# A change to a kernel

A Trainium2 kernel in raw Bass. Each change is traced through the code before it is run; then its result is given, and at the end why.

## The inputs

From the reference program:

~~~python
D_MODEL = 1024
BATCH = 1
SEQ = 256
DEPTH = 1
N_HEADS_ATTN = 8
HEAD_DIM = 64
ATTN_WIDTH = N_HEADS_ATTN * HEAD_DIM
MOBA_BLOCK = 256
MOBA_TOPK = 3
Q_CHUNK = 32
ROPE_THETA = 500000.0
ROT_DIM = HEAD_DIM // 4
CONV_WIDTH = 512
CONV_K = 3
N_BRANCH = 2
IN_COLS = 3 * ATTN_WIDTH + 3 * CONV_WIDTH + N_BRANCH * D_MODEL
N_GROUPS = 4
EXPERTS_PER_GROUP = 8
N_EXPERTS = N_GROUPS * EXPERTS_PER_GROUP
TOPK_IN_GROUP = 2
D_EXPERT = 512
MOE_BLOCK = 128
N_MOD = 6
EPS = 1e-6
PLE_DIM = 256
HG_HEADS = 4
HG_DK = 128
HG_DV = 128
HG_KW = HG_HEADS * HG_DK
HG_VW = HG_HEADS * HG_DV
HG_CHUNK = 64
FOX_HEADS = 8
FOX_DH = 64
FOX_W = FOX_HEADS * FOX_DH
FOX_BLOCK = 128
D_FF = ((-(-8 * D_MODEL // 3) + 255) // 256) * 256
OFF_HG_Q = 0
OFF_HG_F = OFF_HG_Q + HG_KW
OFF_HG_I = OFF_HG_F + HG_KW
OFF_HG_G = OFF_HG_I + HG_VW
OFF_FOX_Q = OFF_HG_G + HG_VW
OFF_FOX_K = OFF_FOX_Q + FOX_W
OFF_FOX_V = OFF_FOX_K + FOX_W
OFF_FOX_F = OFF_FOX_V + FOX_W
OFF_GATE = OFF_FOX_F + FOX_HEADS
def setup_inputs(seed=0):
    out = dict(first_inputs(seed))
    for name, value in second_inputs(seed + 1).items():
        if name != "x":
            out[name + "_2"] = value
    return out
def setup_inputs(seed=0):
    import zlib
    import numpy as np
    out = dict(_drawn_inputs(seed))
    spreads = {}
    factors = {'g_norm1': 4.88,
     'g_norm2': 12.185,
     'g_q': 38.724,
     'g_k': 33.949,
     'conv_b': 37.905,
     'b_rg': 200.0,
     'b_re': 64.0,
     'norm_mix_g_2': 5.412,
     'hg_lb_logits_2': 8.0,
     'hg_onorm_g_2': 31.927,
     'fox_q_norm_g_2': 168.137,
     'fox_k_norm_g_2': 184.277,
     'norm_ffn_g_2': 23.02,
     'norm_ple_g_2': 200.0,
     'p_2': 10.075,
     'w_ple_gate_2': 21.269,
     'w_ple_proj_2': 10.056,
     'fox_f_bias_2': 7.11}
    for name, (base, spread) in spreads.items():
        noise = np.random.default_rng([zlib.crc32(name.encode()), seed]).standard_normal(out[name].shape)
        drawn = base * np.exp(spread * noise) if base else spread * noise
        out[name] = __import__('jax').numpy.asarray(drawn.astype(out[name].dtype))
    for name, factor in factors.items():
        out[name] = (out[name] * factor).astype(out[name].dtype)
    return out
~~~

## The kernel

This version passes the check below. Parts that the changes do not touch are left out, as marked.

~~~python
from contextlib import ExitStack
import concourse.bass as bass
from concourse import mybir
import numpy as np
F32 = mybir.dt.float32
I32 = mybir.dt.int32
F32R = mybir.dt.float32r
ALU = mybir.AluOpType
ACT = mybir.ActivationFunctionType
AX = mybir.AxisListType
P = 128
D = 1024
KD = D // P
T = 256
TT = T // P
HEADS = 8
DH = 64
# ... lines 18 to 23 left out
EXPERTS = GROUPS * PER_GROUP
ROUTES = GROUPS + EXPERTS
PAIRS = EXPERTS // 2
# ... lines 27 to 32 left out
HG = 4
EPS = 1e-6
SCALE = DH ** -0.5
BIG = 1e30
COL = 512
SLOTS = 6
SLOT = KD * COL
LEVELS = [64, 32, 16, 8, 4, 2, 1]
SC = 3 * P
C_IDENT = 0
C_ONES = C_IDENT + P
# ... lines 44 to 46 left out
C_CAUSAL = C_SIN + TT * HALF
C_BEFORE = C_CAUSAL + SC
C_UPTO = C_BEFORE + P
C_LEVEL = C_UPTO + P
C_IOTA = C_LEVEL + len(LEVELS) * P
C_ALL = C_IOTA + CAP
# ... lines 53 to 60 left out
def constant_table():
# ... lines 62 to 65 left out
    causal = np.where(i[None, :] <= i[:, None], 0.0, -BIG)
# ... lines 67 to 76 left out
    for table, at in ((np.cos(angle), C_COS), (np.sin(angle), C_SIN)):
        c[:, at:at + TT * HALF] = table.reshape(TT, P, HALF).transpose(1, 0, 2).reshape(P, TT * HALF)
    return c
class Rotation:
    def __init__(self, psum, first, count, order, done, free, released, uncounted=()):
        self.psum, self.first, self.count, self.done, self.free = psum, first, count, done, free
        self.index = {name: n for n, name in enumerate(order)}
# ... lines 84 to 97 left out
    def claim(self, pe, name):
        assert self.index[name] == self.claimed, (name, self.order[self.claimed])
        self.claimed += 1
        if self.index[name] >= self.count:
            pe.wait_ge(*self.released[self.order[self.index[name] - self.count]])
        return self.bank(name)
    def ready(self, engine, name):
        engine.wait_ge(self.done, self.done_at[name])
        return self.bank(name)
# ... lines 107 to 109 left out
def two_blocks(nc, A, consts, out):
    with ExitStack() as ctx:
# ... lines 112 to 117 left out
        def sem(name):
            if name not in sems:
                sems[name] = ctx.enter_context(nc.semaphore(name))
            return sems[name]
        ps = ctx.enter_context(nc.psum_tensor("ps", [P, 8, 512], F32))
        ring = sb("ring", [P, SLOTS, SLOT])
        cst = sb("cst", [P, C_ALL])
# ... lines 125 to 135 left out
        sp = sb("sp", [P, 4, SC])
        pT = sb("pT", [P, 2, SC])
        acc = sb("acc", [P, 2, COL])
# ... lines 139 to 144 left out
        fz = sb("fz", [P, 4, TT * HEADS])
# ... lines 146 to 168 left out
        ident = cst[:, C_IDENT:C_IDENT + P]
        ones = cst[:, C_ONES:C_ONES + P]
        causal = cst[:, C_CAUSAL:C_CAUSAL + SC]
        before = cst[:, C_BEFORE:C_BEFORE + P]
        upto = cst[:, C_UPTO:C_UPTO + P]
# ... lines 174 to 176 left out
        SECOND = {"": 0, "_b": 1}
        def pc(name, at=0, n=None):
            a = PARAM_AT[name] + at
            return pcol[:, a:a + (dict(PARAM_ROWS)[name] if n is None else n)]
        def part(at, tiles):
            return arena[:, at * T:(at + tiles) * T]
# ... lines 183 to 187 left out
        qT = part(12, 4).rearrange("p (c t) -> p c t", t=T)
        kT = part(16, 4).rearrange("p (c t) -> p c t", t=T)
# ... lines 190 to 195 left out
        pT_flat = flat(pT[:, :, :], "p a b -> p (a b)")
# ... lines 197 to 206 left out
        S = part(0, 1).rearrange("p (t c) -> p t c", t=TT)
# ... lines 208 to 221 left out
        SCRATCH = 2
        khT = xbT
        bT = uT_flat[:, 0:HG * T].rearrange("p (h t) -> p h t", h=HG)
# ... lines 225 to 240 stand in the diff
        act_lead += [flat(twin["ya"][:, :, :, :], "p a c t -> p (a c t)")[:, m * ACTP:(m + 1) * ACTP] for m in range(3)]
        act_rest = [twin["arena"][:, m * ACTP:(m + 1) * ACTP] for m in range(11)]
# ... lines 243 to 254 left out
        UNITS2 = [f"{name}{u}" for name in ("fq", "hf", "hq", "fk", "fv", "hi", "hg") for u in range(2)]
# ... lines 256 to 258 left out
        dense_order += [f"wo{c}{t}" for c, t in WO] + [f"moe{n}" for n in range(4)]
        dense_order += UNITS2 + [f"pa_b{t}{h}" for t, h in TH] + [f"pb_b{t}{h}" for t, h in TH]
# ... lines 261 to 278 stand in the diff
        ADA_ORDER = [0, 1, 2, 3, 6, 7, 8, 9, 4, 5, 10, 11]
        ADA_PE = (0, 1, 2, 3, 4, 5, 10, 11)
# ... lines 281 to 283 left out
        for name in UNITS1:
# ... lines 285 to 290 left out
            if name in ADA_AT:
                small_order.append(f"ada{ADA_AT[name]}")
            if name in ARAW_AT:
                small_order.append(f"araw{ARAW_AT[name]}")
        small_order += ["ada10", "araw11", "ada11", "mt00", "mt01", "mt10", "mt11", "x1t00", "x1t01", "rb",
# ... lines 296 to 303 stand in the diff
        for name in UNITS2:
            if (name, "mid") in ATT2_AT:
                small_order += att2[ATT2_AT[name, "mid"]]
            if name == "fq0":
                small_order.append("fox")
            if name == "fq1":
                small_order.append("rsb")
            if name == "fk0":
# ... lines 312 to 322 stand in the diff
        small_order += ["mt_b00", "mt_b01", "mt_b10", "mt_b11"]
        small_order += [f"xf{t}{h}" for t, h in TH]
        small_order += [f"at{m}" for m in range(FFN_CHUNKS - 2)] + ["ppt", f"at{FFN_CHUNKS - 2}"]
        small_order += [f"pp{t}{h}" for t, h in TH] + [f"at{FFN_CHUNKS - 1}"] + [f"xp{t}{h}" for t, h in TH]
# ... lines 327 to 336 left out
        for tag in ("", "_b"):
            for n in range(4):
                for t in range(TT):
                    dense_released[f"gate{tag}{n}{t}"] = sem("gates_ready"), TT * n + t + 1 + 8 * SECOND[tag]
            for n, (t, h) in enumerate(TH):
                dense_released[f"pa{tag}{t}{h}"] = sem("pa_done"), n + 1 + 4 * SECOND[tag]
                dense_released[f"pb{tag}{t}{h}"] = sem("pb_done"), n + 1 + 4 * SECOND[tag]
# ... lines 344 to 353 left out
        for n, (t, h) in enumerate(TH):
# ... lines 355 to 357 left out
            for tag in ("", "_b"):
                small_released[f"mt{tag}{t}{h}"] = sem("merged_rest"), n + 1 + 4 * SECOND[tag]
            for i, name in enumerate(("xm", "xf", "xp")):
                small_released[f"{name}{t}{h}"] = sem("norm_rest"), TT * KD * i + 4 * n + 4
        for u in range(2):
            small_released[f"ho{u}"] = sem("ho_read"), u + 1
            small_released[f"yt{u}"] = sem("hy_rest"), u + 1
            for tag in ("", "_b"):
                small_released[f"tq{tag}{u}"] = sem("qT_ready"), u + 1 + 2 * SECOND[tag]
                small_released[f"tk{tag}{u}"] = sem("kT_ready"), u + 1 + 2 * SECOND[tag]
# ... lines 368 to 375 left out
                small_released[f"pt{tag}{h}"] = sem("pT_ready"), h + 1 + HEADS * SECOND[tag]
# ... lines 377 to 381 left out
        small = Rotation(ps, 4, 4, small_order, sem("small_done"), [sem(f"small_free{b}") for b in range(4)],
                         small_released)
# ... lines 384 to 387 left out
        def cols(w, at, n=COL):
            return w[:, at:at + n].rearrange("(k p) n -> p k n", p=P)
        def rows_of(w, at=0, n=None):
# ... lines 391 to 412 left out
        def weights(name, slot, loads, unit, size=SLOT):
# ... lines 414 to 466 left out
        DOWN = []
# ... lines 468 to 481 left out
        M = {name: m for m, name in enumerate(split_chunks)}
# ... lines 483 to 493 left out
        def lead_home(m):
# ... lines 495 to 500 left out
            at = 3 if m < 14 else 1
            return at, ring_r[:, at, :]
        def lead_holds(m):
            if m in IN_ARENA:
                return small_after(IN_ARENA[m])
            first = {0: small_after("araw2"), 1: small_after("araw1"), 14: (sem("moe_w3_used"), PAIRS),
# ... lines 507 to 527 left out
        def lead_w(m, at, n=COL):
            return lead_home(m)[1][:, at:at + n]
        def rest_w(m, at, n=COL):
# ... lines 531 to 538 left out
        def _(sp_):
# ... lines 540 to 544 left out
            sp_.dma_start(cst[:, 0:C_FIRST], consts[:, 0:C_FIRST]).then_inc(sem("first_in"), 16)
            load("ada0")
            sp_.dma_start(x[:, :, :], A["x"][0].rearrange("(t p) d -> p t d", p=P)).then_inc(sem("x_in"), 16)
            for name in loads1[1:]:
                load(name)
                if name == "k":
                    sp_.dma_start(cst[:, C_FIRST:], consts[:, C_FIRST:]).then_inc(sem("cst_in"), 16)
# ... lines 552 to 579 left out
        def _(pool):
            nc.gpsimd.memset(uT[:, :, 0:2], 0.0).then_inc(sem("pad_ready"), 1)
            pool.dma_start(br[:, 0:GROUPS], A["b_rg"].to_broadcast([P, GROUPS])).then_inc(sem("route_in"), 16)
            pool.dma_start(br[:, GROUPS:], A["b_re"].to_broadcast([P, EXPERTS])).then_inc(sem("route_in"), 16)
            pool.dma_start(wr[:, :, 0:GROUPS], A["w_rg"][0].rearrange("(k p) n -> p k n", p=P)).then_inc(sem("route_in"), 16)
            pool.dma_start(wr[:, :, GROUPS:], A["w_re"][0].rearrange("(k p) n -> p k n", p=P)).then_inc(sem("route_in"), 16)
            pool.dma_start(wfox[:, :, :], cols(w_in2, 3584, HEADS)).then_inc(sem("fox_in"), 16)
            pool.dma_start(fbias[:, :], A["fox_f_bias_2"].to_broadcast([P, HEADS])).then_inc(sem("fox_in"), 16)
            def rest_weights(m):
                if len(halves(m)) == 2:
                    w, rest, lead = halves(m)[1]
                    pool.wait_ge(sem("w_lead"), lead_done[m + 1])
                    for a in (0, HALF_SLOT // 2):
# ... lines 593 to 615 stand in the diff
                    small.ready(pool, "yt1")
                    pool.dma_start(prows, A["p_2"][0, 0].rearrange("(t p) n -> p t n", p=P)).then_inc(sem("p_in"), 16)
            for m in range(M["pproj"], len(split_chunks)):
                rest_weights(m)
        @block.tensor
        def _(pe):
            mm = nc.tensor.matmul
# ... lines 623 to 626 left out
            def weights_ready(m, at):
                if at < HALF_SLOT:
                    pe.wait_ge(sem("w_rest_a"), m + 1)
                else:
                    pe.wait_ge(sem("w_rest_b"), rest_pool[m] + 1 + (at >= HALF_SLOT + HALF_SLOT // 2))
# ... lines 632 to 642 left out
            def channel_tiles(name, chunk_name, u, h_ready):
                m = M[chunk_name]
                o = dense.claim(pe, name)
                for j in range(2):
                    at = (2 * u + j) * P
# ... lines 648 to 674 left out
            def modulation(c):
                o = small.claim(pe, f"ada{c}")
                if c in ADA_PE:
                    pe.wait_ge(sem("acc_act"), ADA_PE.index(c) + 1)
# ... lines 679 to 691 left out
            def head_transposes(name, row, ready, count):
                pe.wait_ge(sem(ready), count)
                for u in range(2):
                    o = small.claim(pe, f"{name}{u}")
                    for j in range(2):
                        for t in range(TT):
                            c = 2 * u + j
                            last = nc.tensor.transpose(o[:, j * T + t * P:j * T + (t + 1) * P],
                                                       row[:, t, c * P:(c + 1) * P], ident)
                    last.then_inc(small.done, 1)
            def scores(tag, h):
                o = small.claim(pe, f"qk{tag}{h}")
# ... lines 704 to 709 stand in the diff
            def probs_transposes(tag, h):
                o = small.claim(pe, f"pt{tag}{h}")
                pe.wait_ge(sem("probs_ready"), h + 1 + HEADS * SECOND[tag])
# ... lines 713 to 715 left out
            def weighted_values(tag, h):
                o = small.claim(pe, f"pv{tag}{h}")
                pe.wait_ge(sem("pT_ready"), h + 1 + HEADS * SECOND[tag])
                a = DH * (h % 2)
                p = pT[:, h % 2, :]
                mm(o[a:a + DH, 0:P], lhsT=vrow[:, 0, h * DH:(h + 1) * DH], rhs=p[:, 0:P], start=True, stop=True)
                for t in range(TT):
# ... lines 723 to 741 stand in the diff
                    else:
                        weighted_values(tag, h)
            def merged_transposes(tag, t):
                for h in range(2):
                    pe.wait_ge(sem("merged_ready"), 2 * t + h + 1 + 4 * SECOND[tag])
# ... lines 747 to 754 left out
            nc.tensor.transpose(o[:, 0:KD], prow[0:KD, :], ident[0:KD, 0:KD]).then_inc(small.done, 1)
            pe.wait_ge(sem("params_in"), 16 * (len(PARAM_ROWS) - 1))
            o = small.claim(pe, "params")
            nc.tensor.transpose(o[:, 0:PARAM_N], prow[0:PARAM_N, :], ident[0:PARAM_N, 0:PARAM_N]).then_inc(small.done, 1)
# ... lines 759 to 788 left out
            def out_rows(tag, c, t):
                m = M[f"wo{tag}{c}"]
                o = dense.claim(pe, f"wo{tag}{c}{t}")
                for k in range(KD):
                    pe.wait_ge(sem("merged_rest"), 2 * t + k // 4 + 1 + 4 * SECOND[tag])
# ... lines 794 to 868 left out
            def pair_of_experts(i, done, ahead, signal, base):
# ... lines 870 to 888 left out
                for half, Y in enumerate((HA, HB)):
# ... lines 890 to 894 left out
                    last.then_inc(sem(f"moe_ys{half}_done"), 1)
                pe.wait_ge(sem("moe_st_ready"), i + done + 1)
                for half in range(2):
                    pe.wait_ge(sem(f"moe_ys{half}_ready"), i + done + 1)
# ... lines 899 to 934 left out
            def level(name):
                n = level_names.index(name)
# ... lines 937 to 955 stand in the diff
                pe.wait_ge(*rows_ready("hi", 1))
                for t in range(TT):
                    o = small.claim(pe, f"ho{t}")
                    for h in range(HG):
                        into, v = o[:, h * P:(h + 1) * P], irow[:, :, h * P:(h + 1) * P]
# ... lines 961 to 969 left out
            for name in UNITS2:
# ... lines 971 to 973 left out
                else:
                    at = ATT2_AT.get((name, "mid"))
# ... lines 976 to 980 left out
                    token_factors()
                if name == "fk0":
# ... lines 983 to 993 stand in the diff
                if (name, "end") in ATT2_AT:
                    attention_step("_b", att2[ATT2_AT[name, "end"]])
# ... lines 996 to 998 left out
            pe.wait_ge(sem("values_rest"), 2 * HEADS)
# ... lines 1000 to 1045 left out
            def down_tile(f, t):
                c = f // 4
                m, first = M[f"down{c}"], DOWN[c][0]
                for h in range(2):
                    at = (f - first) * D + h * COL
# ... lines 1051 to 1076 left out
        def _(act_):
# ... lines 1078 to 1092 left out
                af(pT[:, h % 2, :], src[:, 0:SC], ACT.Copy).then_inc(sem("pT_ready"), 1)
# ... lines 1094 to 1125 left out
            def norm_leads(name, gain_name, units):
                for t, h in units:
                    src = small.ready(act_, f"{name}{t}{h}")
                    for j in range(4):
                        k = 4 * h + j
                        af(lead_h[:, k, t * P:(t + 1) * P], src[:, j * P:(j + 1) * P], ACT.Identity,
                           scale=pc(gain_name, k, 1)).then_inc(sem("norm_lead"), 1)
# ... lines 1133 to 1153 left out
            def modulation_out(c):
                src = small.ready(act_, f"ada{c}")
                if c in ADA_ROWS:
                    half = c % 2
                    into = (ga1b if c < 6 else ga2b)[:, half * COL:(half + 1) * COL]
# ... lines 1159 to 1176 left out
            for k in range(KD):
                af(lead_h[:, k, :], xnT[:, k, :], ACT.Identity, bias=mod[:, k:k + 1],
                   scale=scale1[:, k:k + 1]).then_inc(sem("h1_lead"), 1)
# ... lines 1180 to 1228 left out
            af(r1[:, 6, :], r1[:, 5, :], ACT.Exp).then_inc(sem("second_exp_ready"), 1)
            def experts(rounds, done, ahead):
                def tokens_out(count):
                    act_.wait_ge(sem("moe_gather0_done"), count)
                    for k in range(4):
                        af(xs[:, k, :], GA[:, k * P:(k + 1) * P], ACT.Identity, scale=scale2[:, k:k + 1],
                           bias=mod[:, 3 * KD + k:3 * KD + k + 1]).then_inc(sem("moe_xs0_ready"), 1)
# ... lines 1236 to 1258 left out
            def decay(n):
                act_.wait_ge(sem("diff_ready"), n + 1)
                af(E[n % 2], E[n % 2], ACT.Exp).then_inc(sem("decay_ready"), 1)
            for unit in UNITS2:
# ... lines 1263 to 1274 left out
                elif name == "hf":
                    if u == 0:
                        act_.wait_ge(sem("fox_abs_ready"), 1)
                        af(fz[:, 2, :], fz[:, 1, :], ACT.Exp, scale=-1.0).then_inc(sem("fox_exp_ready"), 1)
                        act_.wait_ge(sem("fox_exp_ready"), 1)
# ... lines 1280 to 1285 stand in the diff
                        af(QE[0], QE[0], ACT.Ln).then_inc(sem("logf_ready"), 1)
                    act_.wait_ge(sem("hq_scaled"), u + 1)
                    af(two_tiles(QE[1], u), two_tiles(qhT, u), ACT.Tanh, scale=0.5).then_inc(sem("hq_tanh"), 1)
                elif name == "hg":
                    src = dense.ready(act_, unit)
                    af(sg[:, u, :], src, ACT.Tanh, scale=rs[:, 3, u:u + 1]).then_inc(sem("hg_tanh"), 1)
                else:
                    n = int(name[-1])
                    src = dense.ready(act_, unit)
                    af(gates[:, u, n * COL:(n + 1) * COL], src, ACT.Tanh, scale=rs[:, 3, u:u + 1]).then_inc(sem("gates_ready"), 1)
                if unit == "fq1":
                    src = small.ready(act_, "rsb")
                    af(rsb, src[:, 0:T], ACT.Copy).then_inc(sem("rsb_ready"), 1)
# ... lines 1299 to 1318 stand in the diff
                        af(ya_l[:, :, t * P:(t + 1) * P], src.rearrange("p (c t) -> p c t", t=P), ACT.Identity,
                           scale=oghalf[:, 0:1]).then_inc(sem("hy_lead"), 1)
# ... lines 1321 to 1340 left out
            for m in range(FFN_CHUNKS):
                lead_weights(M["ffn0"] + m + 1)
                for t in range(TT):
# ... lines 1344 to 1347 left out
                    af(fsil[t], src[:, 0:T], ACT.Silu, scale=rs[:, 4, t:t + 1]).then_inc(sem("fsil_ready"), 1)
# ... lines 1349 to 1376 left out
        def _(dve):
            v = nc.vector
            chain = [0]
            def link(ins):
                chain[0] += 1
                ins.then_inc(sem("dve_chain"), 1)
                dve.wait_ge(sem("dve_chain"), chain[0])
            def mark(ins):
                chain[0] += 1
                ins.then_inc(sem("dve_chain"), 1)
            def settle():
                dve.wait_ge(sem("dve_chain"), chain[0])
            def release(ins, banks, name):
                ins.then_inc(*banks.freed(name))
                dve.wait_ge(*banks.released[name])
# ... lines 1392 to 1407 left out
            def head_norm(row, n, rope, signal):
# ... lines 1409 to 1423 left out
                t4 = [rtmp[:, i, :].rearrange("p (t h r) -> p t h r", t=TT, h=HEADS) for i in range(4)]
                for dst, a, b in ((0, x1, c4), (1, x2, s4), (2, x2, c4), (3, x1, s4)):
                    mark(v.tensor_tensor(t4[dst], a, b, ALU.mult))
# ... lines 1427 to 1444 stand in the diff
                    else:
                        release(ins, small, f"qk{tag}{h}")
                v.tensor_scalar(aneg[:, h, :], amax[:, h, :], -SCALE, None, ALU.mult).then_inc(sem("max_ready"), 1)
            def normalise(tag, h):
                dve.wait_ge(sem("exp_ready"), 2 * h + 2 + 2 * HEADS * SECOND[tag])
# ... lines 1450 to 1453 left out
            def values_rest(tag, h, y_lead, y_rest):
                src = small.ready(dve, f"pv{tag}{h}")
                dve.wait_ge(sem("values_lead"), h + 1 + HEADS * SECOND[tag])
                a = DH * (h % 2)
                v.tensor_tensor(y_rest[a:a + DH, h // 2, :], src[a:a + DH, 0:T],
                                y_lead[a:a + DH, h // 2, :].bitcast(F32), ALU.subtract).then_inc(sem("values_rest"), 1)
# ... lines 1460 to 1463 left out
            def rest_weights(m):
                w, rest, lead = halves(m)[0]
                dve.wait_ge(sem("w_lead"), lead_done[m] + 1)
                v.tensor_tensor(rest, w, lead.bitcast(F32), ALU.subtract).then_inc(sem("w_rest_a"), 1)
            def gated_a(tag, t, h):
                src = dense.ready(dve, f"pa{tag}{t}{h}")
                dve.wait_ge(sem("gates_ready"), TT * h + t + 1 + 8 * SECOND[tag])
                g = gates[:, t, h * COL:(h + 1) * COL]
                v.scalar_tensor_tensor(g, g, 1.0, src, ALU.add, ALU.mult).then_inc(sem("pa_done"), 1)
            def gated_b(tag, t, h):
                src = dense.ready(dve, f"pb{tag}{t}{h}")
                n = 2 * t + h + 1 + 4 * SECOND[tag]
                dve.wait_ge(sem("gates_ready"), TT * (2 + h) + t + 1 + 8 * SECOND[tag])
                g = gates[:, t, D + h * COL:D + (h + 1) * COL]
                into = merged[:, t, h * COL:(h + 1) * COL]
# ... lines 1479 to 1481 left out
                v.tensor_tensor(into, into, g, ALU.add).then_inc(sem("merged_ready"), 1)
            def merged_rests(tag, t):
                for h in range(2):
                    src = small.ready(dve, f"mt{tag}{t}{h}")
                    dve.wait_ge(sem("merged_lead"), 2 * t + h + 1 + 4 * SECOND[tag])
# ... lines 1487 to 1518 left out
            def modulation(c):
                slot = arrived(dve, f"ada{c}")
                small.ready(dve, f"ada{ADA_ORDER[acc_n[c] - 2]}")
                into, w = ada_acc(c), wide(slot)
# ... lines 1523 to 1561 left out
            for n in range(HEADS + 4):
# ... lines 1563 to 1568 left out
                    u = n - 4
                    src = dense.ready(dve, f"bg{u}")
                    v.tensor_tensor(two_tiles(ybT, u), pair(src), two_tiles(xbT, u), ALU.mult).then_inc(sem("yb_ready"), 1)
# ... lines 1572 to 1578 stand in the diff
                    conv(2 * (n - 2))
                    conv(2 * (n - 2) + 1)
                if n in (7, 8):
# ... lines 1582 to 1611 left out
            for n, (c, t) in enumerate(WO):
# ... lines 1613 to 1617 left out
                into = x[:, t, c * COL:(c + 1) * COL]
                v.tensor_tensor(into, into, wo_tmp, ALU.add).then_inc(sem("x1_ready"), 1)
# ... lines 1620 to 1630 left out
            index = cst[:, C_IOTA:C_IOTA + EXPERTS].unsqueeze(1)
# ... lines 1632 to 1686 left out
            def experts(first_round, rounds, done, ahead):
# ... lines 1688 to 1697 left out
                with dve.Fori(0, PAIRS * rounds) as i:
# ... lines 1699 to 1706 left out
                    for half, Y in enumerate((HA, HB)):
                        dve.wait_ge(sem(f"moe_ys{half}_done"), i + done + 1)
                        v.tensor_tensor(ys[:, half * COL:(half + 1) * COL], Y, ga2b[:, half * COL:(half + 1) * COL],
                                        ALU.mult).then_inc(sem(f"moe_ys{half}_ready"), 1)
# ... lines 1711 to 1733 left out
            v.scalar_tensor_tensor(fz[:, 1, :], fz[:, 3, :], -1.0, fz[:, 3, :], ALU.mult, ALU.max).then_inc(sem("fox_abs_ready"), 1)
            link(v.tensor_scalar(fz[:, 0, :], fz[:, 3, :], 0.0, None, ALU.min))
            dve.wait_ge(*rows_ready("fq", 1))
# ... lines 1737 to 1743 left out
            rest_weights(M["hq"])
            hf_scaled(1)
# ... lines 1746 to 1755 stand in the diff
            v.tensor_scalar(khT, fg, -0.5, 0.5, ALU.mult, ALU.add).then_inc(sem("fg_ready"), 1)
            rest_weights(M["fk"])
            dve.wait_ge(sem("logf_ready"), 1)
# ... lines 1759 to 1769 left out
            for u in range(2):
                dve.wait_ge(sem("hq_tanh"), u + 1)
                link(v.scalar_tensor_tensor(two_tiles(qhT, u), two_tiles(QE[1], u), 1.0, two_tiles(qhT, u), ALU.add, ALU.mult))
# ... lines 1773 to 1779 stand in the diff
                    mark(v.tensor_tensor(d[:, :, 0:P], b[:, :, P - 1:P].to_broadcast([P, HG, P]), b[:, :, 0:P],
                                    ALU.subtract))
                    last = v.tensor_copy(d[:, :, P:T], b[:, :, P:T])
                else:
                    m = int(name[3:])
                    b, d = (z.rearrange("p h (n two m) -> p (h n) two m", two=2, m=m) for z in (bT, E[n % 2]))
                    mid = b[:, :, 0, m - 1:m].to_broadcast([P, HG * T // (2 * m), m])
                    mark(v.tensor_tensor(d[:, :, 0, :], mid, b[:, :, 0, :], ALU.subtract))
# ... lines 1788 to 1809 stand in the diff
                release(v.scalar_tensor_tensor(sg[:, u, :], sg[:, u, :], 1.0, src, ALU.add, ALU.mult), dense, f"hg{u}")
            dve.wait_ge(sem("scores_zeroed"), 1)
            n_levels = len(level_names)
            for step in range(n_levels + 1):
# ... lines 1814 to 1825 stand in the diff
                    gate_out(step - 8)
            scores_out(n_levels - 1)
            def hgrn_rows():
                for t in range(TT):
                    src = small.ready(dve, f"ho{t}")
                    dve.wait_ge(sem("hsq_ready"), HG * (t + 1))
# ... lines 1832 to 1843 left out
            def hgrn_rests():
                for t in range(TT):
                    src = small.ready(dve, f"yt{t}")
                    dve.wait_ge(sem("hy_lead"), t + 1)
                    v.scalar_tensor_tensor(ya_r[:, :, t * P:(t + 1) * P], src.rearrange("p (c t) -> p c t", t=P), oghalf[:, 0:1],
# ... lines 1849 to 1863 stand in the diff
            rest_weights(M["pb_b"])
            for t, h in TH:
                gated_a("_b", t, h)
# ... lines 1867 to 1875 stand in the diff
                src = dense.ready(dve, f"wo_b{c}{t}")
                into = x[:, t, c * COL:(c + 1) * COL]
                v.scalar_tensor_tensor(into, src, 0.5, into, ALU.mult, ALU.add).then_inc(sem("x3_ready"), 1)
# ... lines 1879 to 1907 left out
            for n, (t, h) in enumerate(TH):
                src = dense.ready(dve, f"down{t}{h}")
                into = x[:, t, h * COL:(h + 1) * COL]
                v.tensor_tensor(into, into, src, ALU.add).then_inc(sem("x4_ready"), 1)
# ... lines 1912 to 1916 left out
            for n, (c, t) in enumerate(WO):
                dve.wait_ge(sem("ple_tanh"), n + 1)
                into = x[:, t, c * COL:(c + 1) * COL]
                link(v.scalar_tensor_tensor(th[n % 2], th[n % 2], 1.0, pph[:, t, c * COL:(c + 1) * COL], ALU.add, ALU.mult))
                v.tensor_tensor(into, into, th[n % 2], ALU.add).then_inc(sem("out_ready"), 1)
# ... lines 1922 to 1940 left out
~~~

## The check

Each version is built for the chip and then run in the instruction-level simulator with its race detector on. The run must end, and the outputs must be finite and agree with the reference within bounds. A version can fail by a data race, a semaphore race, a deadlock, NaN or inf, wrong values, a read of memory that it has not written, or a refusal by the build. The simulator fills memory that was never written with NaN and refuses most reads of bytes that still belong to an earlier tile.

## Change 1, to the kernel above

~~~diff
--- before.py
+++ after.py
@@ -225,16 +225,17 @@
         qhT = ring[:, SCRATCH, 0:4 * T].rearrange("p (h t) -> p h t", h=HG)
         irow = ring[:, SCRATCH, 4 * T:8 * T].rearrange("p (t c) -> p t c", t=TT)
         yrow = ring[:, SCRATCH, 8 * T:12 * T].rearrange("p (t c) -> p t c", t=TT)
-        fmask = ring[:, SCRATCH, 12 * T:12 * T + SC]
         rsb = ring[:, SCRATCH, 14 * T:15 * T]
         ya_flat = flat(ya[:, :, :, :], "p a c t -> p (a c t)")
         E = [ya[:, n, :, :] for n in range(2)]
         G16 = gates_flat.rearrange("p (n t) -> p n t", t=T)
         QE = [G16[:, 4 * n:4 * n + 4, :] for n in range(2)]
-        KE = [G16[:, 8 + 4 * n:12 + 4 * n, :] for n in range(2)]
+        KE = [part(0, 4).rearrange("p (h t) -> p h t", t=T),
+              ring[:, SCRATCH, 8 * T:12 * T].rearrange("p (h t) -> p h t", t=T)]
+        QL = [ring[:, SCRATCH, (12 + 2 * n) * T:(14 + 2 * n) * T] for n in range(2)]
         sg = ga2b[:, :].rearrange("p (t c) -> p t c", t=TT)
         scT = flat(ybT[:, :, :], "p c t -> p (c t)").rearrange("p (n t) -> p n t", t=P)
-        scX = pT_flat[:, 0:HG * P].rearrange("p (h t) -> p h t", t=P)
+        scX = acc[:, 0, :].rearrange("p (h t) -> p h t", t=P)
         hsq = [ya_flat[:, n * P:(n + 1) * P] for n in range(HG * TT)]
         ACTP = 2 * T
         act_lead = [flat(twin["gates"][:, :, :], "p t c -> p (t c)")[:, m * ACTP:(m + 1) * ACTP] for m in range(8)]
@@ -261,18 +262,18 @@
         dense_order += [f"wo_b{c}{t}" for c, t in WO]
         dense_order += [f"ffn{m}{t}" for m in range(FFN_CHUNKS) for t in range(TT)]
         dense_order += [f"down{t}{h}" for t, h in TH] + [f"ple{c}{t}" for c, t in WO]
-        def attention_names(n, tag, bias):
+        def attention_names(n, tag):
             names = []
             if n < HEADS:
-                names += [f"bias{n}"] * bias + [f"qk{tag}{n}"]
+                names.append(f"qk{tag}{n}")
             if 0 <= n - 2 < HEADS:
                 names.append(f"pt{tag}{n - 2}")
             if 0 <= n - 3 < HEADS:
                 names.append(f"pv{tag}{n - 3}")
             return names
         ATT_STEPS = HEADS + 3
-        att1 = [attention_names(n, "", False) for n in range(ATT_STEPS)]
-        att2 = [attention_names(n, "_b", True) for n in range(ATT_STEPS)]
+        att1 = [attention_names(n, "") for n in range(ATT_STEPS)]
+        att2 = [attention_names(n, "_b") for n in range(ATT_STEPS)]
         ATT1_AT = {unit: n for n, unit in enumerate(UNITS1[UNITS1.index("xb1"):][:ATT_STEPS])}
         ADA_AT = {"v0": 6, "cg0": 7, "bg1": 8, "gate01": 9, "gate20": 4, "gate30": 5}
         ARAW_AT = {"gate11": 4, "gate21": 5, "gate31": 10}
@@ -296,8 +297,8 @@
                         "x1t10", "lgt0", "x1t11", "lgt1", "rank"]
         n_block1 = len(small_order)
         level_names = ["cross"] + [f"lev{m}" for m in LEVELS] + ["diag"]
-        level_units = {n: ["cross"] if n == "cross" else [n + "a", n + "b"] for n in level_names}
-        LEVEL_AT = {unit: n for n, unit in enumerate(UNITS2[UNITS2.index("fk1"):][:len(level_names)])}
+        level_units = {n: [n] if n != "diag" else ["diaga", "diagb"] for n in level_names}
+        LEVEL_AT = {unit: n for n, unit in enumerate(UNITS2[UNITS2.index("fv0"):][:len(level_names)])}
         places = [(unit, half) for unit in UNITS2[UNITS2.index("gate_b10"):] for half in ("mid", "end")]
         ATT2_AT = {place: n for n, place in enumerate(places[:ATT_STEPS])}
         small_order += [f"xm{t}{h}" for t, h in TH]
@@ -312,11 +313,11 @@
                 small_order += ["tq_b0", "tq_b1"]
             if name in LEVEL_AT:
                 small_order += level_units[level_names[LEVEL_AT[name]]]
-            if name == "hi0":
+            if name == "hg0":
                 small_order += ["tk_b0", "tk_b1"]
-            if name == "gate_b10":
+            if name == "gate_b11":
                 small_order += ["ho0", "ho1"]
-            if name == "gate_b20":
+            if name == "gate_b21":
                 small_order += ["yt0", "yt1"]
             if (name, "end") in ATT2_AT:
                 small_order += att2[ATT2_AT[name, "end"]]
@@ -593,23 +594,11 @@
                         b = a + HALF_SLOT // 2
                         nc.gpsimd.tensor_tensor(rest[:, a:b], w[:, a:b], lead[:, a:b].bitcast(F32),
                                                 ALU.subtract).then_inc(sem("w_rest_b"), 1)
-            def decayed_keys(n):
-                pool.wait_ge(sem("decay_ready"), n + 1)
-                if n >= 2:
-                    small.ready(pool, level_units[level_names[n - 2]][-1])
-                nc.gpsimd.tensor_tensor(KE[n % 2], khT, E[n % 2], ALU.mult).then_inc(sem("ke_ready"), 1)
             for m in range(M["fq"]):
                 rest_weights(m)
             dense.ready(pool, "pb11")
             nc.gpsimd.memset(scT, 0.0).then_inc(sem("scores_zeroed"), 1)
-            for m in range(M["fq"], M["fv"] + 1):
-                rest_weights(m)
-            decayed_keys(0)
-            for n in range(1, len(level_names) - 1):
-                decayed_keys(n)
-                if n % 2 == 1:
-                    rest_weights(M["fv"] + (n + 1) // 2)
-            for m in range(M["gate_b2"], M["pproj"]):
+            for m in range(M["fq"], M["pproj"]):
                 rest_weights(m)
                 if m == M["pb_b"]:
                     dense.ready(pool, "gate_b31")
@@ -704,6 +693,16 @@
                 pe.wait_ge(sem("qT_ready"), h // 4 + 1 + 2 * SECOND[tag])
                 pe.wait_ge(sem("kT_ready"), h // 4 + 1 + 2 * SECOND[tag])
                 a = DH * (h % 2)
+                if SECOND[tag]:
+                    pe.wait_ge(sem("fox_c_ready"), 1)
+                    first, second = (fz[:, 0, t * HEADS + h:t * HEADS + h + 1].to_broadcast([P, P]) for t in range(TT))
+                    for n, (t, s) in enumerate(((0, 0), (1, 0), (1, 1))):
+                        into = o[:, n * P:(n + 1) * P]
+                        mm(into, lhsT=qT[a:a + DH, h // 2, t * P:(t + 1) * P], rhs=kT[a:a + DH, h // 2, s * P:(s + 1) * P],
+                           start=True, stop=False)
+                        mm(into, lhsT=first, rhs=ones if s else upto, start=False, stop=s == 0)
+                    mm(o[:, 2 * P:SC], lhsT=second, rhs=upto, start=False, stop=True).then_inc(small.done, 1)
+                    return
                 mm(o[:, 0:P], lhsT=qT[a:a + DH, h // 2, 0:P], rhs=kT[a:a + DH, h // 2, 0:P], start=True, stop=True)
                 mm(o[:, P:SC], lhsT=qT[a:a + DH, h // 2, P:T], rhs=kT[a:a + DH, h // 2, :], start=True,
                    stop=True).then_inc(small.done, 1)
@@ -723,19 +722,10 @@
                     last = mm(o[a:a + DH, P:T], lhsT=vrow[:, t, h * DH:(h + 1) * DH], rhs=p[:, (1 + t) * P:(2 + t) * P],
                               start=t == 0, stop=t == 1)
                 last.then_inc(small.done, 1)
-            def key_bias(h):
-                o = small.claim(pe, f"bias{h}")
-                pe.wait_ge(sem("fox_c_ready"), 1)
-                first, second = (fz[:, 0, t * HEADS + h:t * HEADS + h + 1].to_broadcast([P, P]) for t in range(TT))
-                mm(o[:, 0:P], lhsT=first, rhs=upto, start=True, stop=True)
-                mm(o[:, P:T], lhsT=first, rhs=ones, start=True, stop=False)
-                mm(o[:, P:T], lhsT=second, rhs=upto, start=False, stop=True).then_inc(small.done, 1)
             def attention_step(tag, names):
                 for name in names:
                     h = int(name[-1])
-                    if name.startswith("bias"):
-                        key_bias(h)
-                    elif name.startswith("qk"):
+                    if name.startswith("qk"):
                         scores(tag, h)
                     elif name.startswith("pt"):
                         probs_transposes(tag, h)
@@ -937,19 +927,28 @@
                 if name != "diag":
                     pe.wait_ge(sem("qe_ready"), n + 1)
                     pe.wait_ge(sem("ke_ready"), n + 1)
-                q, k = (qhT, khT) if name == "diag" else (QE[n % 2], KE[n % 2])
                 if name == "cross":
                     o = small.claim(pe, "cross")
                     for h in range(HG):
-                        last = mm(o[:, h * P:(h + 1) * P], lhsT=k[:, h, 0:P], rhs=q[:, h, P:T], start=True, stop=True)
+                        last = mm(o[:, h * P:(h + 1) * P], lhsT=KE[n % 2][:, h, 0:P], rhs=QL[n % 2][:, h * P:(h + 1) * P],
+                                  start=True, stop=True)
+                    last.then_inc(small.done, 1)
+                    return
+                if name != "diag":
+                    o = small.claim(pe, name)
+                    for j in range(HG * TT):
+                        h, t = j // TT, j % TT
+                        half = slice(j * P // 2, (j + 1) * P // 2)
+                        last = mm(o[:, half], lhsT=KE[n % 2][:, h, t * P:(t + 1) * P], rhs=QL[n % 2][:, half], start=True,
+                                  stop=True)
                     last.then_inc(small.done, 1)
                     return
                 for u, unit in enumerate(level_units[name]):
                     o = small.claim(pe, unit)
                     for j in range(4):
                         h, t = (4 * u + j) // TT, j % TT
-                        last = mm(o[:, j * P:(j + 1) * P], lhsT=k[:, h, t * P:(t + 1) * P],
-                                  rhs=q[:, h, t * P:(t + 1) * P], start=True, stop=True)
+                        last = mm(o[:, j * P:(j + 1) * P], lhsT=khT[:, h, t * P:(t + 1) * P],
+                                  rhs=qhT[:, h, t * P:(t + 1) * P], start=True, stop=True)
                     last.then_inc(small.done, 1)
             def hgrn_values():
                 pe.wait_ge(*small.released["diagb"])
@@ -983,11 +982,11 @@
                     head_transposes("tq_b", qrow, "q_normed", 2)
                 if name in LEVEL_AT:
                     level(level_names[LEVEL_AT[name]])
-                if name == "hi0":
+                if name == "hg0":
                     head_transposes("tk_b", krow, "k_normed", 2)
-                if name == "gate_b10":
+                if name == "gate_b11":
                     hgrn_values()
-                if name == "gate_b20":
+                if name == "gate_b21":
                     for t in range(TT):
                         pe.wait_ge(sem("y_rows"), t + 1)
                         transposes(f"yt{t}", yrow[:, t, :], 0)
@@ -1280,6 +1279,11 @@
                         af(fz[:, 2, :], fz[:, 2, :], ACT.Ln, bias=1.0).then_inc(sem("fox_ln_ready"), 1)
                     act_.wait_ge(sem("hf_scaled"), u + 1)
                     af(two_tiles(khT, u), two_tiles(khT, u), ACT.Exp, scale=-1.0).then_inc(sem("hf_exp"), 1)
+                    if u == 1:
+                        act_.wait_ge(sem("hf_exp"), 2)
+                        af(khT, khT, ACT.Ln, bias=1.0).then_inc(sem("hf_ln"), 1)
+                        act_.wait_ge(sem("hf_ln"), 1)
+                        af(QE[0], khT, ACT.Exp, scale=-1.0).then_inc(sem("sigmoid_ready"), 1)
                 elif name == "hq":
                     if u == 0:
                         act_.wait_ge(sem("fg_ready"), 1)
@@ -1299,20 +1303,21 @@
                 if unit == "fk0":
                     for i in range(2):
                         copy_out(two_tiles(qT, i), small, f"tq_b{i}", "qT_ready")
+                if unit == "fk1":
                     decay(0)
                 if unit in LEVEL_AT and LEVEL_AT[unit] + 1 < len(level_names) - 1:
                     decay(LEVEL_AT[unit] + 1)
-                if unit == "hi0":
+                if unit == "hg0":
                     for i in range(2):
                         copy_out(two_tiles(kT, i), small, f"tk_b{i}", "kT_ready")
-                if unit == "gate_b10":
+                if unit == "gate_b11":
                     for t in range(TT):
                         src = small.ready(act_, f"ho{t}")
                         for h in range(HG):
                             c = t * HG + h
                             af(hsq[c], src[:, h * P:(h + 1) * P], ACT.Square,
                                accum_out=hms[:, c:c + 1]).then_inc(sem("hsq_ready"), 1)
-                if unit == "gate_b20":
+                if unit == "gate_b21":
                     for t in range(TT):
                         src = small.ready(act_, f"yt{t}")
                         act_.wait_ge(sem("hsq_ready"), TT * HG)
@@ -1427,18 +1432,12 @@
                 settle()
                 link(v.tensor_tensor(x1, t4[0], t4[1], ALU.subtract))
                 v.tensor_tensor(x2, t4[2], t4[3], ALU.add).then_inc(sem(signal), 1)
-            def score_max(tag, h, bias):
+            def score_max(tag, h):
                 if h >= 4:
                     small.ready(dve, f"pt{tag}{h - 4}")
-                mask = causal
-                if bias:
-                    b = small.ready(dve, f"bias{h}")
-                    mask = fmask
-                    link(v.tensor_tensor(mask[:, 0:P], causal[:, 0:P], b[:, 0:P], ALU.add))
-                    release(v.tensor_tensor(mask[:, P:SC], causal[:, P:SC], b[:, 0:T], ALU.add), small, f"bias{h}")
                 src = small.ready(dve, f"qk{tag}{h}")
                 for t, (a, b) in enumerate(((0, P), (P, SC))):
-                    ins = v.tensor_tensor_reduce(out=sp[:, h % 4, a:b], in0=src[:, a:b], in1=mask[:, a:b], scale=1.0,
+                    ins = v.tensor_tensor_reduce(out=sp[:, h % 4, a:b], in0=src[:, a:b], in1=causal[:, a:b], scale=1.0,
                                                  scalar=-3e38, op0=ALU.add, op1=ALU.max, accum_out=amax[:, h, t:t + 1])
                     if t == 0:
                         link(ins)
@@ -1572,7 +1571,7 @@
                 if n >= 4:
                     values_rest("", n - 4, ya_l, ya_r)
                 if n < HEADS:
-                    score_max("", n, False)
+                    score_max("", n)
                 if 1 <= n <= HEADS:
                     normalise("", n - 1)
                 if n in (2, 3):
@@ -1746,10 +1745,8 @@
             dve.wait_ge(sem("fox_ln_ready"), 1)
             link(v.tensor_tensor(fz[:, 0, :], fz[:, 0, :], fz[:, 2, :], ALU.subtract))
             v.tensor_scalar(fz[:, 0, :], fz[:, 0, :], -1.0 / SCALE, None, ALU.mult).then_inc(sem("fox_c_ready"), 1)
-            dve.wait_ge(sem("hf_exp"), 2)
+            dve.wait_ge(sem("sigmoid_ready"), 1)
             fg = QE[0]
-            link(v.tensor_scalar(khT, khT, 1.0, None, ALU.add))
-            link(v.reciprocal(fg, khT))
             for h in range(HG):
                 mark(v.tensor_scalar(fg[:, h, :], fg[:, h, :], lbt[:, 4, h:h + 1], lbt[:, 7, h:h + 1], ALU.mult, ALU.add))
             settle()
@@ -1773,7 +1770,6 @@
             def differences(n):
                 name = level_names[n]
                 if n >= 2:
-                    dve.wait_ge(sem("ke_ready"), n - 1)
                     dve.wait_ge(sem("qe_ready"), n - 1)
                 if name == "cross":
                     b, d = bT, E[n % 2]
@@ -1788,22 +1784,46 @@
                     last = v.tensor_tensor(d[:, :, 1, :], b[:, :, 1, :], mid, ALU.subtract)
                 settle()
                 last.then_inc(sem("diff_ready"), 1)
-            def decayed_queries(n):
+            def decayed(n):
+                name = level_names[n]
                 dve.wait_ge(sem("decay_ready"), n + 1)
                 if n >= 2:
-                    small.ready(dve, level_units[level_names[n - 2]][-1])
-                v.tensor_tensor(QE[n % 2], qhT, E[n % 2], ALU.mult).then_inc(sem("qe_ready"), 1)
+                    small.ready(dve, level_names[n - 2])
+                if name == "cross":
+                    k, key, d, q, query, e = (z[:, :, at:at + P] for z, at in ((KE[n % 2], 0), (khT, 0), (E[n % 2], 0), (qhT, P),
+                                                                               (qhT, P), (E[n % 2], P)))
+                    q = QL[n % 2].rearrange("p (h t) -> p h t", t=P)
+                else:
+                    m = int(name[3:])
+                    k, key, d, query, e = (z.rearrange("p h (n two m) -> p (h n) two m", two=2, m=m)[:, :, half, :]
+                                           for z, half in ((KE[n % 2], 0), (khT, 0), (E[n % 2], 0), (qhT, 1), (E[n % 2], 1)))
+                    q = QL[n % 2].rearrange("p (n m) -> p n m", m=m)
+                v.tensor_tensor(k, key, d, ALU.mult).then_inc(sem("ke_ready"), 1)
+                v.tensor_tensor(q, query, e, ALU.mult).then_inc(sem("qe_ready"), 1)
             def scores_out(n):
                 name = level_names[n]
                 if name == "cross":
                     src = small.ready(dve, "cross")
                     release(v.tensor_copy(scX.rearrange("p h t -> p (h t)"), src), small, "cross")
-                    return
-                at = C_IDENT if name == "diag" else C_LEVEL + (n - 1) * P
-                mask = cst[:, at:at + P].bitcast(I32).unsqueeze(1).to_broadcast([P, 4, P])
-                for u, unit in enumerate(level_units[name]):
-                    src = small.ready(dve, unit)
-                    release(v.copy_predicated(scT[:, 4 * u:4 * u + 4, :], mask, src.rearrange("p (n t) -> p n t", t=P)), small, unit)
+                elif name == "diag":
+                    mask = ident.bitcast(I32).unsqueeze(1).to_broadcast([P, 4, P])
+                    for u, unit in enumerate(level_units[name]):
+                        src = small.ready(dve, unit)
+                        release(v.copy_predicated(scT[:, 4 * u:4 * u + 4, :], mask, src.rearrange("p (n t) -> p n t", t=P)),
+                                small, unit)
+                else:
+                    m = int(name[3:])
+                    at = C_LEVEL + (n - 1) * P
+                    src = small.ready(dve, name)
+                    for t in range(TT):
+                        into = scT[:, t * HG:(t + 1) * HG, :].rearrange("p n (b two m) -> p n b two m", two=2, m=m)[:, :, :, 1, :]
+                        mask = cst[:, at:at + P].bitcast(I32).rearrange("p (b two m) -> p b two m", two=2, m=m)[:, :, 1, :]
+                        part_ = src[:, t * T:(t + 1) * T].rearrange("p (n b m) -> p n b m", n=HG, m=m)
+                        ins = v.copy_predicated(into, mask.unsqueeze(1).to_broadcast([P, HG, P // (2 * m), m]), part_)
+                        if t == 0:
+                            mark(ins)
+                        else:
+                            release(ins, small, name)
             def gate_out(u):
                 src = dense.ready(dve, f"hg{u}")
                 dve.wait_ge(sem("hg_tanh"), u + 1)
@@ -1814,12 +1834,12 @@
                 if step < n_levels - 1:
                     differences(step)
                 if 1 <= step < n_levels:
-                    decayed_queries(step - 1)
+                    decayed(step - 1)
                 if step >= 2:
                     scores_out(step - 2)
-                if step in (2, 4, 6, 8):
-                    rest_weights(M["fv"] + step // 2)
-                if step == 3:
+                if step in (1, 3, 5, 7):
+                    rest_weights(M["hi"] + step // 2)
+                if step == 4:
                     dve.wait_ge(*rows_ready("fk", 1))
                     head_norm(krow, 3, False, "k_normed")
                 if step >= 8:
@@ -1849,15 +1869,15 @@
                                            ya_l[:, :, t * P:(t + 1) * P].bitcast(F32), ALU.mult,
                                            ALU.subtract).then_inc(sem("hy_rest"), 1)
             for n in range(HEADS + 4):
-                if n == 5:
+                if n == 7:
                     hgrn_rests()
                 if n >= 4:
                     values_rest("_b", n - 4, yb_l, yb_r)
                 if n < HEADS:
-                    score_max("_b", n, True)
+                    score_max("_b", n)
                 if 1 <= n <= HEADS:
                     normalise("_b", n - 1)
-                if n == 1:
+                if n == 2:
                     hgrn_rows()
                 if n in (1, 5, 9):
                     rest_weights(M["gate_b2"] + (n - 1) // 4)
@@ -1867,9 +1887,9 @@
             rest_weights(M["wo_b0"])
             for t, h in TH[0:3]:
                 gated_b("_b", t, h)
-            rest_weights(M["wo_b1"])
             merged_rests("_b", 0)
             gated_b("_b", 1, 1)
+            rest_weights(M["wo_b1"])
             merged_rests("_b", 1)
             rest_weights(M["ffn0"])
             for n, (c, t) in enumerate(WO):
~~~

### Trace

1. Hunks in order.
 - Views: `fmask` goes; `KE[0]` becomes `part(0, 4)`, `KE[1]` ring slot 2 at 8T..12T, `QL[0]` 12T..14T, `QL[1]` 14T..16T; `scX` becomes `acc[:, 0, :]`.
 - Orders: `bias` names go; each level takes one small bank except `diag`; levels start at `fv0`; `tk_b` moves to `hg0`, `ho` to `gate_b11`, `yt` to `gate_b21`.
 - Pool loses `decayed_keys`. PE folds the bias into `qk_b` and halves the level queries. ACT computes the sigmoid and moves `decay(0)`. DVE gets `decayed`, a halved `scores_out`, shifted rest steps, and `rest_weights(M["wo_b1"])` later.

2. Space in slot 2. `SLOT` is 4096 floats, which is 16T, so `QL[1]` ends exactly at the slot's end. It covers `rsb` (14T..15T). Could `rsb` still be needed? It scales the channel tiles on DVE (hf and hq); `decayed(1)` runs at step 2 of the later loop, behind `hq_tanh`, which follows `hq_scaled`. `KE[1]` is `yrow`; that is written in `hgrn_rows`, after `small.ready(dve, "ho…")`, which follows every level matmul. Both aliases are ordered in the printed lines. Other owners of `part(0, 4)` at this time and of `acc` are in left-out lines.

3. Shapes in `decayed`. Cross: k, key and d are [P,4,128]; q is `QL` as 4×128. Level m: the half view is [P, 512/m, m], since 4·256/(2m)=512/m; `QL` "(n m)" has 512/m runs. For m=64 that is 8 runs, for m=1 it is 512. Run order is (h, n), so each (h,t) owns 64 consecutive columns, and `j = h*2+t` with `slice(j*64,(j+1)*64)` matches. The matmul output is 512 columns, one bank.

4. `scores_out`. `scT` index n is h*TT+t, as `diag` shows. `into` takes entries 4t..4t+3 and `src[:, t*256:(t+1)*256]` holds j=4t..4t+3. `part_` is [P,4,64/m,m], and P/(2m)=64/m, so all three shapes agree. Three free dimensions already occur in `head_norm`'s `t4` operands, though not in `copy_predicated`; nothing printed forbids it.

5. `KE` columns of second halves are not rewritten per level, yet `lhsT=KE[n % 2][:, h, t*P:(t+1)*P]` reads them. Does this poison scores? Column k of the stationary operand reaches only output partition k, and the level mask picks key rows in first halves only, so stale rows are never copied. Were those bytes ever written? `KE[1]` lies in a ring slot that carried weight loads. `KE[0]` at lev32 reads columns 160..191, never touched by cross (0:128); arena tiles 0..3 held block 1 data such as `S`, while the full list is left out. This stays a residual risk.

6. WAR on E and KE. `differences(n)` waits only `qe_ready >= n-1`; the ke read of E was issued before the qe one on DVE. The Trainium skill states that VectorE is strict FIFO and that a held-free next op may still overlap visibility, so the concern is a read before a later write. The qe op's completion follows the ke op in that pipeline, and the existing `differences` similarly signals two writes by its last. The `small.ready(dve, level_names[n - 2])` wait keeps `KE` and `QL` from being overwritten under PE.

7. Bias fold. Groups: (0,0) qk then first·upto, stop; (1,0) qk then first·upto, stop; (1,1) qk, first·ones, then second·upto with stop. Old bias was upto for key tile 0 in both query tiles and ones+upto for tile 1: equal. Does a later `start=True` destroy earlier columns? It clears bits, not data, in the bank, as the Trainium skill's PSUM page says, and the earlier group is already closed. Rows 64-high and 128-high alternate within the group; the 128-row tile overlaps both row positions, so the two cannot run concurrently as disjoint row tiles. `fox_c_ready` is still awaited.

8. Sigmoid. exp(-ln(1+e^-z)) equals the old reciprocal. ACT waits `hf_exp >= 2`, then `hf_ln >= 1`; DVE waits `sigmoid_ready` before rewriting `fg` and `khT`, so the reads of `khT` are finished.

9. Level schedule. PE: fv0 cross, fv1 lev64, hi0 lev32, hi1 lev16, hg0 lev8+tk, hg1 lev4, gate_b00 lev2, gate_b01 lev1, gate_b10 diag. DVE step s does diff s, decayed s-1, scores s-2. First trip: dec0 at step 1 needs `decay(0)` from `fk1`, whose diff is at step 0. Middle: step 5 dec4 needs lev32 done; step 4 gives `k_normed` before `tk_b`. Last: dec7 at step 8 needs lev4; gate_out(0) at step 8 frees hg0's dense bank for gate_b10 (gate_b10 is four after hg0), and that step waits only up to lev2. gate_b11 needs hg1, freed at step 9 after lev1. Acyclic.

10. Small banks. Order: cross, 64, 32, 16, 8, tk0, tk1, 4, 2, 1, qk0, diaga, diagb, qk1, qk2, pt0, ho0, ho1, qk3, pt1, pv0. lev4 needs lev16 freed (step 5), lev1 needs tk0, diaga needs lev4 (step 7), diagb lev2 (step 8), qk1 lev1 (step 9), ho1 qk1 (score_max 1), pv0 ho0 (rows at n=2). `hgrn_rows` at n=2 follows score_max(2), whose qk2 precedes ho. yt0 needs pv2 and yt1 needs qk6, both freed at n=6; `hgrn_rests` is at n=7. The PE claim code follows the same order as `small_order`. ACT's attention placement is left out.

11. Why `scX` moved: pt0 now comes before ho0, so `pT` would be overwritten while scX was needed; `acc` avoids it. hgrn reads after `released["diagb"]`, which follows the cross copy on DVE.

12. Rest order. Steps 1,3,5,7 give hi, hg, gate_b0, gate_b1, then gate_b2 at n=1: `w_rest_a` still counts in chunk order. Pool runs straight through with `w_lead` waits. `wo_b1` moves later but stays between wo_b0 and ffn0, and gated_b(1,1) does not depend on it. PE meets wo_b0 first. `ke_ready` reaches 8 from DVE alone, matching PE's n+1.

13. Weighing: shapes, masks, counts and bank order close. The riskiest new access is `KE[0]` in `part(0, 4)`, not all of whose other owners are printed; within the printed lines, `small.ready(dve, level_names[n - 2])` and the level mask cover its reuse. No fault follows from the shown code, so the forecast is that the version passes, with the hidden arena and `acc` owners as the main doubt.

Verdict before the run: it passes the check (chance of passing: 73 in 100).

### Result

The version passed the check. It also gave the right result on a Trainium2 chip.

## Why change 1 passed

A near version failed with a data race:

~~~text
RaceCondition: Single-core race (core 0)
WRITE(pT) without proper synchronization with prior op READ(pT) which is PE instruction #3014, but this WRITE is only synchronized with PE instructions through #2997.
Prior Instruction I-3693 :  PE Matmult wait:S[small_free3]>=6 out=[dt.float32@ps_set+3584:[[4096, 128], [1, 128]]] in=[dt.float32@ring_set+9216:[[24576, 128], [1, 128]], dt.float32@pT_set:[[768, 128], [1, 128]]] start_tensor_calc=True stop_tensor_calc=False tile_size=(128, 128) tile_position=(0, 0) 
[cut]
~~~

From that version to this one:

~~~diff
--- before.py
+++ after.py
@@ -236,5 +236,5 @@
         sg = ga2b[:, :].rearrange("p (t c) -> p t c", t=TT)
         scT = flat(ybT[:, :, :], "p c t -> p (c t)").rearrange("p (n t) -> p n t", t=P)
-        scX = pT_flat[:, 0:HG * P].rearrange("p (h t) -> p h t", t=P)
+        scX = acc[:, 0, :].rearrange("p (h t) -> p h t", t=P)
         hsq = [ya_flat[:, n * P:(n + 1) * P] for n in range(HG * TT)]
         ACTP = 2 * T
~~~

The easiest place to break is the cross-score buffer. `places` starts second-block attention at `gate_b10`, and `pt_b0` is claimed before `ho0` and `ho1`. So ACT's `af(pT[:, h % 2, :], src[:, 0:SC], ACT.Copy)` can run once the transposes are done, while the later value matmuls still need `scX`. The line that keeps this right is `scX = acc[:, 0, :].rearrange(...)`.

The near version left `scX` in `pT_flat[:, 0:HG * P]`, whose first 384 columns are `pT[:, 0, :]`. Its message names a PE read of `pT_set` at offset 0, 128 wide, with the other operand at `ring_set+9216`. That is 2·4096 + 4·256, the start of `irow`. The output at 3584 is 7·512, PSUM bank 7, the small bank of `ho1`. So the read is the cross term of `ho1`, head 0. The writer is likely the copy after `pt_b0`: the write was synchronized with PE only through #2997, and the read is #3014.

The rule comes from the message: a write over bytes that another engine reads must wait for that read. The Trainium skill's overview likewise says that engines order each other only through semaphores. Other uses of `acc` are in left-out lines; the passing run shows no conflict there. The version was also right on the chip.

The trace in hindsight. The forecast was right. Step 11 decided it: "pt0 now comes before ho0, so `pT` would be overwritten while scX was needed", which is what the near run reported. Recounted: `ho1` is four places after `qk1` in the small order, `yt0` after `pv2`, `yt1` after `qk6`; `ke_ready` ends at 8; lev32 reads columns 160..191 of `KE[0]`, which neither it nor cross writes, and the same holds for 224..255, which step 5 does not list.

Step 13 ranked `KE[0]` as the riskiest access, where the near run points to `scX`. Steps 2, 5 and 13 left the `arena` and `acc` owners open, and steps 9, 10 and 12 rest partly on left-out dense, ACT and chunk orders. The passing run settles these for the checker, and the chip gave the right result.

To carry over. When a change moves an attention step ahead of the matmuls that read a scratch view, check which buffer the view aliases and whether the step's writer waits for those reads. Here the early copy into `pT` required the cross scores to live outside `pT`; this version puts them in `acc`.
